# A change to a kernel

A Trainium2 kernel in raw Bass. Each change is traced through the code before it is run; then its result is given, and at the end why.

## The inputs

From the reference program:

~~~python
D_MODEL = 1024
BATCH = 1
SEQ = 256
DEPTH = 2
ROPE_THETA = 10000.0
NORM_EPS = 1e-6
NEG_INF = -1e30
FORCED_SCORE = 1e4
MLSTM_HEADS = 4
MLSTM_DH = D_MODEL // 8
MLSTM_W = MLSTM_HEADS * MLSTM_DH
MLSTM_CHUNK = 64
MLSTM_CONV = 4
MLSTM_GATE_CAP = 15.0
MOBA_HEADS = 4
MOBA_DH = D_MODEL // 8
MOBA_W = MOBA_HEADS * MOBA_DH
MOBA_BLOCK = 256
MOBA_TOPK = 3
MOBA_QCHUNK = 16
EVEN_SPLITS = (2 * MLSTM_W, 3 * MLSTM_W, 4 * MLSTM_W, 4 * MLSTM_W + 2 * MLSTM_HEADS,
               4 * MLSTM_W + 2 * MLSTM_HEADS + MOBA_W, 4 * MLSTM_W + 2 * MLSTM_HEADS + 2 * MOBA_W)
EVEN_IN = 4 * MLSTM_W + 2 * MLSTM_HEADS + 3 * MOBA_W
NSA_HEADS = 8
NSA_GROUPS = 2
NSA_REP = NSA_HEADS // NSA_GROUPS
NSA_DH = D_MODEL // 8
NSA_W = NSA_HEADS * NSA_DH
NSA_KV_W = NSA_GROUPS * NSA_DH
CMP_LEN = 32
CMP_STRIDE = 16
CMP_HIDDEN = 256
SEL_BLOCK = 64
SEL_TOPN = 8
WINDOW = 512
NSA_QCHUNK = 32
ODD_IN = NSA_W + 6 * NSA_KV_W + 3 * NSA_HEADS
MOE_GROUPS = 4
MOE_EXPERTS_PER_GROUP = 4
~~~

The reference program's inputs, by name, type and shape:

~~~text
x: float32 [1, 256, 1024]
mix_norm_0: float32 [1024]
w_in_0: float32 [1024, 3592]
mlstm_conv_0: float32 [4, 1024]
mlstm_gate_b_0: float32 [8]
mlstm_head_norm_0: float32 [512]
w_out_0: float32 [1024, 1024]
ffn_norm_0: float32 [1024]
router_group_0: float32 [1024, 4]
router_group_b_0: float32 [4]
router_expert_0: float32 [1024, 16]
router_expert_b_0: float32 [16]
moe_w1_0: float32 [16, 1024, 256]
moe_w3_0: float32 [16, 1024, 256]
moe_w2_0: float32 [16, 256, 1024]
mix_norm_1: float32 [1024]
w_in_1: float32 [1024, 2584]
nsa_cmp_pos_1: float32 [2, 32, 128]
nsa_cmp_k1_1: float32 [4096, 256]
nsa_cmp_k2_1: float32 [256, 128]
nsa_cmp_v1_1: float32 [4096, 256]
nsa_cmp_v2_1: float32 [256, 128]
w_out_1: float32 [1024, 1024]
ffn_norm_1: float32 [1024]
router_group_1: float32 [1024, 4]
router_group_b_1: float32 [4]
router_expert_1: float32 [1024, 16]
router_expert_b_1: float32 [16]
moe_w1_1: float32 [16, 1024, 256]
moe_w3_1: float32 [16, 1024, 256]
moe_w2_1: float32 [16, 256, 1024]
final_norm: float32 [1024]
~~~

## The kernel

This version passes the check below. Parts that the changes do not touch are left out, as marked.

~~~python
import concourse.bass as bass
from concourse import mybir
from contextlib import ExitStack
P = 128
T = 256
TT = T // P
D = 1024
KD = D // P
DH = 128
SCALE = float(DH) ** -0.5
EPS = 1e-6
NEG = -1e30
MH = 4
GATE_CAP = 15.0
# ... lines 15 to 19 left out
GROUPS, PER_GROUP = 4, 4
EXPERTS = GROUPS * PER_GROUP
HID = D // 4
CAP = 64
LOGITS = GROUPS + EXPERTS
# ... lines 25 to 29 left out
BANK = 512
# ... lines 31 to 41 left out
class Jobs:
    def __init__(self, filled, emptied):
        self.filled_sem, self.emptied_sem = filled, emptied
        self.n_filled, self.n_emptied = [0] * 8, [0] * 8
        self.last = [None] * 8
        self.at = {}
        self.next = 0
    def plan(self, name, emptied=None, bank=None):
        if bank is None:
            bank = self.next
        self.next = (bank + 1) % 8
        self.n_filled[bank] += 1
        if emptied is None:
            self.n_emptied[bank] += 1
            emptied = (self.emptied_sem[bank], self.n_emptied[bank])
        self.at[name] = dict(bank=bank, filled=(self.filled_sem[bank], self.n_filled[bank]), emptied=emptied,
                             before=self.last[bank])
        self.last[bank] = emptied
def hybrid_kernel(nc, A, out):
# ... lines 61 to 67 left out
    with ctx:
# ... lines 69 to 75 left out
        xT = sb("xT", [P, KD, T])
# ... lines 77 to 85 left out
        router_g = [sb(f"router_g{i}", [P, KD, GROUPS]) for i in range(2)]
        router_e = [sb(f"router_e{i}", [P, KD, EXPERTS]) for i in range(2)]
        router_w = [sb(f"router_w{i}", [P, KD, LOGITS]) for i in range(2)]
# ... lines 89 to 92 left out
        arena = sb("arena", [P, ARENA])
        def C(name, rows=P):
            a, n = CONST_COLS[name]
            return const[0:rows, a:a + n]
        ident = C("ident")
        top = [0]
        def view(n, shape=None, parts=P, at=None):
            if at is None:
                at = top[0]
                top[0] += n
                assert top[0] <= ARENA, top[0]
            a = arena[0:parts, at:at + n]
            if shape is None:
                return a
            names = "abcd"[:len(shape)]
            return a.rearrange(f"p ({' '.join(names)}) -> p {' '.join(names)}", **dict(zip(names, shape)))
        yT = view(KD * T, (KD, T))
        NPROB, NPT = 4, 3
        probs = [view(384) for _ in range(NPROB)]
        probsT = [view(384) for _ in range(NPT)]
# ... lines 113 to 116 left out
        mark = top[0]
        qkT = view(8 * T, (8, T))
        rope_raw = view(8 * T, (8, T))
        rope_out = view(8 * T, (8, T))
        rope_cos = [hs[:, 0, i * 2 * T:(i + 1) * 2 * T] for i in range(2)]
        rope_sin = [hs[:, 1, i * 2 * T:(i + 1) * 2 * T] for i in range(2)]
        v_ext = view(TT * MH * (DH + 1), (TT, MH, DH + 1))
        v_b = view(TT * MH * DH, (TT, MH * DH))
        og = view(TT * MH * DH, (TT, MH * DH))
# ... lines 126 to 136 stand in the diff
        e16 = [view(TT * EXPERTS, (TT, EXPERTS)) for _ in range(5)]
        t1 = [view(TT) for _ in range(10)]
        rexp = [g4[1], t1[6]]
        posm = view(TT * EXPERTS, (TT, EXPERTS))
        comb = view(TT * EXPERTS, (TT, EXPERTS))
        sel = view(TT * EXPERTS, (TT, EXPERTS))
        pick = [view(TT * S2, (TT, S2)) for _ in range(2)]
        wpick = [view(TT * S2, (TT, S2)) for _ in range(2)]
        xg = [view(KD * S2, (KD, S2)) for _ in range(2)]
        silu_t = view(HID)
        hdn = view(HID)
        turned = [view(HID + T) for _ in range(2)]
# ... lines 149 to 157 left out
        probsT1 = probsT + [view(384)]
# ... lines 159 to 183 left out
        ones_set, bias_scaled = sem("ones_set"), sem("bias_scaled")
        conv_seeded, qk_ready = sem("conv_seeded"), sem("qk_ready")
        cos_done, rope_ready = sem("cos_done"), sem("rope_ready")
        og_ready = sem("og_ready")
        tanh_done, logf_done, nm_ready, expnm_ready, m_ready = (sem("tanh_done"), sem("logf_done"), sem("nm_ready"),
                                                                sem("expnm_ready"), sem("m_ready"))
        arg_ready, decay_ready = sem("arg_ready"), sem("decay_ready")
        lstm_sq, denom_sq, lstm_rstd, lstm_y = sem("lstm_sq"), sem("denom_sq"), sem("lstm_rstd"), sem("lstm_y")
# ... lines 192 to 206 left out
        more_done = [sem(f"more_done{i}") for i in range(2)]
        more_base = [sem(f"more_base{i}") for i in range(2)]
        router_packed, out_stored = sem("router_packed"), sem("out_stored")
        w_in_0 = A["w_in_0"].rearrange("(p k) n -> p k n", k=KD)
# ... lines 211 to 219 stand in the diff
              + [("rope", i, 256 * i) for i in range(4)]
              + [("rope", 4, QW + 2 * KW), ("rope", 5, QW + 4 * KW)]
              + [("vsw", 0, QW + 3 * KW), ("vsw", 1, QW + 5 * KW)])
        N_Z0, N_Z1, N_MOE = len(Z0), len(Z1), 3 * EXPERTS
# ... lines 224 to 236 left out
        jobs = Jobs(bank_filled, bank_emptied)
        def plan_norm(n):
            for j in range(4):
                jobs.plan(("x", n, j))
        def plan_out(layer):
            for i in range(4):
                jobs.plan(("o", layer, i), emptied=(h_updated, 4 * layer + i + 1))
# ... lines 244 to 273 stand in the diff
            for j in range(4):
                jobs.plan(("x", n, j), bank=j)
            jobs.plan(("logits", layer), bank=2)
            jobs.plan(("pos", layer), bank=3)
# ... lines 278 to 281 left out
        Z1_ORDER = [("z", 0), ("z", 1), ("z", 2), ("cmp1", 0), ("cmp1", 1), ("fold", 0), ("fold", 1),
                    ("z", 3), ("swap", 0), ("kcmp",), ("vcmp",), ("z", 4), ("swap", 1), ("z", 5), ("swap", 2),
                    ("z", 6), ("swap", 3), ("cS",), ("z", 7), ("swap", 4), ("gate1",), ("swap", 5), ("z", 8),
                    ("aS", 0), ("aS", 1), ("z", 9)]
# ... lines 286 to 294 left out
        for hd in range(NH + 1):
# ... lines 296 to 308 left out
        def open_bank(pe, name):
            if jobs.at[name]["before"] is not None:
                pe.wait_ge(*jobs.at[name]["before"])
            return bank(name)
        def fill(ins, name):
            ins.then_inc(jobs.at[name]["filled"][0], 1)
        def wait_filled(eng, name):
            eng.wait_ge(*jobs.at[name]["filled"])
            return bank(name)
        def emptied(ins, name):
            ins.then_inc(jobs.at[name]["emptied"][0], 1)
        def wait_emptied(eng, name):
            eng.wait_ge(*jobs.at[name]["emptied"])
        def mm(o, lhsT, rhs, first=True, last=True):
            return nc.tensor.matmul(o, lhsT, rhs, start=first, stop=last)
        def flip(o, i):
            n = i.shape[0]
            return nc.tensor.transpose(o, i, ident[0:n, 0:n])
# ... lines 327 to 350 left out
        def _(sp):
# ... lines 352 to 360 left out
            def wait_used(n):
# ... lines 362 to 369 left out
                if name[0] == "z":
                    sp.wait_ge(*jobs.at[("z", layer, i)]["filled"])
                elif name[0] == "o":
                    if i < 3:
                        sp.wait_ge(wout_used, 3 * layer + i + 1)
                    else:
                        sp.wait_ge(*jobs.at[("o", layer, 3)]["filled"])
                elif name == "cmp":
                    if i % 4 < 3:
                        sp.wait_ge(cmp_used, 3 * (i // 4) + i % 4 + 1)
                    else:
                        sp.wait_ge(*jobs.at[("cmp1", i // 4)]["filled"])
# ... lines 382 to 446 left out
            for i in range(N_Z0):
                load_z(0, i)
                if i == 0:
                    sp.dma_start(w_gate0[:, :, :], w_in_0[:, :, 4 * W0:4 * W0 + 2 * MH]).then_inc(gate0_loaded, 16)
# ... lines 451 to 477 left out
        def _(pool):
            steps = [0]
            def step(ins):
                steps[0] += 1
                ins.then_inc(pool_step, 1)
                pool.wait_ge(pool_step, steps[0])
            nc.gpsimd.memset(v_ext[:, :, :, DH:DH + 1], 1.0).then_inc(ones_set, 1)
            nc.gpsimd.memset(row[5], 1.0).then_inc(ones_set, 1)
# ... lines 486 to 490 left out
                nc.gpsimd.tensor_tensor(rstd[:, n, :], rstd[:, n, :], C("power")[:, 0:TT], ALU.pow)\
                    .then_inc(rstd_ready, 1)
            def rope(layer, i, raw, cosd):
                z = [k for k, zz in enumerate((Z0, Z1)[layer]) if zz[0] == "rope"][i]
                wait_emptied(pool, ("z", layer, z))
                done = 4 * layer + i
                if i >= 2:
                    pool.wait_ge(rope_ready, done - 1)
                c = C("cos").unsqueeze(1).to_broadcast([P, 2, T])
                nc.gpsimd.tensor_tensor(cosd[i % 2].rearrange("p (a b) -> p a b", a=2), raw, c, ALU.mult)\
                    .then_inc(cos_done, 1)
            norm(0)
            pool.wait_ge(gate0_loaded, 16 * N_GATE0)
# ... lines 504 to 515 stand in the diff
                g = head_gain[:, 256 * i:256 * i + 256].unsqueeze(1).to_broadcast([P, TT, 256])
                nc.gpsimd.tensor_tensor(o, o, g, ALU.mult).then_inc(og_ready, 1)
            def normalise(layer, u):
                _, _, _, gate = unit(layer, u)
                k = useq(layer, u)
                pool.wait_ge(arec_ready, k)
                p = probs[u % NPROB]
                for t, (a, b) in enumerate(((0, 128), (128, 384))):
                    ins = nc.gpsimd.tensor_scalar(p[:, a:b], p[:, a:b], arec[:, u % NPROB, t:t + 1],
                                                  1.0 if gate is None else gate[t], ALU.mult, ALU.mult)
# ... lines 526 to 534 stand in the diff
                nc.gpsimd.memset(blocks[kv][:, :, NG * NCMP:QUARTER], 0.0).then_inc(pads_zeroed, 1)
            for i in range(6):
                raw = q_raw[:, 2 * i:2 * i + 2, :] if i < 4 else kk_raw[:, 2 * i - 8:2 * i - 6, :]
                rope(1, i, raw, rope_cos)
# ... lines 539 to 543 left out
        def _(act):
            steps = [0]
            def step(ins):
                steps[0] += 1
                ins.then_inc(act_step, 1)
                act.wait_ge(act_step, steps[0])
# ... lines 550 to 552 left out
            def norm(n):
# ... lines 554 to 557 left out
                nc.scalar.activation(hs[:, 0, :], h[:, 0, :], ACT.Copy, scale=rstd[:, n, 0:1]).then_inc(hsA_ready, 1)
            def norm_evac(n):
# ... lines 560 to 563 left out
                for j in (1, 3):
                    b = wait_filled(act, ("x", n, j))
                    for k in (2 * j, 2 * j + 1):
                        a = (k - 2 * j) * T
                        ins = nc.scalar.activation(xT[:, k, :], b[:, a:a + T], ACT.Copy, scale=norm_gain[:, n, k:k + 1])
                    emptied(ins, ("x", n, j))
            def copy_out(dst, name, src=None):
                b = wait_filled(act, name)
                emptied(nc.scalar.activation(dst, b if src is None else src(b), ACT.Copy), name)
            norm(0)
            norm_evac(0)
            b = wait_filled(act, "gate0")
            act.wait_ge(bias_scaled, 1)
            for i in range(2):
# ... lines 578 to 583 stand in the diff
                for k in (2 * i, 2 * i + 1):
                    a = (k - 2 * i) * T
                    tap = cols[:, (CONV - 1) * 8 + k:(CONV - 1) * 8 + k + 1]
                    ins = nc.scalar.activation(qkT[:, k, :], b[:, a:a + T], ACT.Copy, scale=tap)
                ins.then_inc(conv_seeded, 1)
            def conv_silu(i):
                wait_emptied(act, ("z", 0, i))
                nc.scalar.activation(qkT[:, 2 * i:2 * i + 2, :], qkT[:, 2 * i:2 * i + 2, :], ACT.Silu)\
                    .then_inc(qk_ready, 1)
            for i in range(4):
# ... lines 594 to 623 stand in the diff
                p = probs[u % NPROB]
                for t, (a, b) in enumerate(((0, 128), (128, 384))):
                    ins = nc.scalar.activation(p[:, a:b], p[:, a:b], ACT.Exp, bias=abias[:, u % NPROB, t:t + 1],
                                               scale=SCALE, accum_out=asum[:, u % NPROB, t:t + 1])
                ins.then_inc(aexp_done, 1)
            def lstm_decay(hd):
                act.wait_ge(arg_ready, hd + 1)
                nc.scalar.activation(arg[hd % 2], arg[hd % 2], ACT.Exp).then_inc(decay_ready, 1)
            def lstm_num(hd):
                b = wait_filled(act, ("mN", hd))
                if hd:
                    act.wait_ge(lstm_sq, hd)
                for t in range(TT):
                    c = t * (DH + 1)
                    nc.scalar.activation(junk[t], b[:, c:c + DH], ACT.Square,
# ... lines 639 to 653 stand in the diff
                for i in range(2):
                    act.wait_ge(r_exp_in, 2 * layer + i + 1)
                    a = rexp[i]
                    nc.scalar.activation(a, a, ACT.Exp).then_inc(r_exp_out, 1)
# ... lines 658 to 703 left out
            nc.scalar.activation(pc, pc, ACT.Exp, scale=SCALE).then_inc(pc_exp_out, 1)
# ... lines 705 to 727 left out
        def _(vec):
            steps = [0]
            def step(ins):
                steps[0] += 1
                ins.then_inc(vec_step, 1)
                vec.wait_ge(vec_step, steps[0])
            V = nc.vector
            def norm(n):
                vec.wait_ge(rstd_ready, n + 1)
                V.tensor_scalar(hs[:, 1, :], h[:, 1, :], rstd[:, n, 1:2], None, ALU.mult).then_inc(hsV_ready, 1)
# ... lines 738 to 747 left out
            def swap(layer, i):
                b = wait_filled(vec, ("swap", layer, i))
                s = C("sin").unsqueeze(1).to_broadcast([P, 2, T])
                sn = rope_sin[i % 2]
                emptied(V.tensor_tensor(sn.rearrange("p (a b) -> p a b", a=2), b.rearrange("p (a b) -> p a b", a=2), s,
                                        ALU.mult), ("swap", layer, i))
                wait_emptied(vec, ("swap", layer, i))
                vec.wait_ge(cos_done, 4 * layer + i + 1)
                if layer == 0:
                    dst = rope_out[:, 2 * i:2 * i + 2, :]
                else:
                    dst = q_rot[:, 2 * i:2 * i + 2, :] if i < 4 else kk_rot[:, 2 * i - 8:2 * i - 6, :]
                V.tensor_tensor(dst.rearrange("p a b -> p (a b)"), sn, rope_cos[i % 2], ALU.add).then_inc(rope_ready, 1)
            def scores(layer, u):
                k, r = useq(layer, u), u % NPROB
                b = wait_filled(vec, ("aS", layer, u))
                if u >= NPROB:
                    vec.wait_ge(*jobs.at[("aT", layer, u - NPROB)]["filled"])
                for t, (a, z) in enumerate(((0, 128), (128, 384))):
                    ins = V.tensor_tensor_reduce(out=probs[r][:, a:z], in0=b[:, a:z], in1=C("mask_ts")[:, a:z],
                                                 scale=1.0, scalar=-3e38, op0=ALU.add, op1=ALU.max,
                                                 accum_out=amax[:, r, t:t + 1])
                emptied(ins, ("aS", layer, u))
                wait_emptied(vec, ("aS", layer, u))
                V.tensor_scalar(abias[:, r, :], amax[:, r, :], -SCALE, None, ALU.mult).then_inc(abias_ready, 1)
            def sums(layer, u):
                k, r = useq(layer, u), u % NPROB
                vec.wait_ge(aexp_done, k)
                V.reciprocal(arec[:, r, :], asum[:, r, :]).then_inc(arec_ready, 1)
            norm(0)
# ... lines 778 to 784 stand in the diff
                    s = CONV - 1 - j
                    for k in (2 * i, 2 * i + 1):
                        a = (k - 2 * i) * T
                        ins = V.scalar_tensor_tensor(out=qkT[:, k, s:T], in0=b[:, a:a + T - s],
                                                     scalar=cols[:, j * 8 + k:j * 8 + k + 1], in1=qkT[:, k, s:T],
                                                     op0=ALU.mult, op1=ALU.add)
                        if j:
                            ins.then_inc(vec_step, 1)
                            steps[0] += 1
# ... lines 794 to 813 stand in the diff
                V.scalar_tensor_tensor(out=arg[hd % 2][:, 0:T], in0=C("mask_sT"), scalar=acols[:, 0, hd:hd + 1],
                                       in1=b[:, a:a + T], op0=ALU.add, op1=ALU.subtract)
                V.scalar_tensor_tensor(out=arg[hd % 2][:, T:384], in0=C("mask_sT")[:, 0:P],
                                       scalar=acols[:, 1, hd:hd + 1], in1=b[:, a + P:a + T],
                                       op0=ALU.add, op1=ALU.subtract).then_inc(arg_ready, 1)
            def lstm_weights(hd):
                b = wait_filled(vec, ("mS", hd))
                vec.wait_ge(decay_ready, hd + 1)
                if hd >= 2:
# ... lines 823 to 833 stand in the diff
            step(V.scalar_tensor_tensor(out=th[1], in0=den, scalar=-1.0, in1=den, op0=ALU.mult, op1=ALU.max))
            step(V.tensor_tensor(th[1], th[1], acols[:, 2:4, :], ALU.max))
# ... lines 836 to 841 stand in the diff
            for hd in range(MH):
                for t in range(TT):
                    o = og[:, t, hd * DH:(hd + 1) * DH]
                    ins = V.scalar_tensor_tensor(out=o, in0=num[:, t, hd, 0:DH],
                                                 scalar=small0[:, 5, t * MH + hd:t * MH + hd + 1], in1=o,
                                                 op0=ALU.mult, op1=ALU.mult)
                if hd % 2:
                    ins.then_inc(lstm_y, 1)
            b = wait_filled(vec, ("yt", 0))
            emptied(V.tensor_copy(yT[:, 0:2, :].rearrange("p a b -> p (a b)"), b), ("yt", 0))
            def add_out(layer):
                for i in range(4):
                    b = wait_filled(vec, ("o", layer, i))
                    piece = h[:, i // 2, (i % 2) * BANK:(i % 2 + 1) * BANK]
                    V.tensor_tensor(piece, b, piece, ALU.add).then_inc(h_updated, 1)
            add_out(0)
            def moe(layer):
# ... lines 859 to 865 left out
                bias = router_b[layer][:, :].unsqueeze(1).to_broadcast([P, TT, LOGITS])
# ... lines 867 to 869 left out
                gmax, gsum, gw, m1, m2, wm, dif, w1, w2, _ = t1
# ... lines 871 to 877 left out
                V.tensor_tensor(g4[1], gl, wide(gmax, GROUPS), ALU.subtract).then_inc(r_exp_in, 1)
# ... lines 879 to 888 left out
                V.tensor_tensor(sel, e16[1], e16[2], ALU.add).then_inc(sel_ready, 1)
                V.tensor_tensor(dif, m2, m1, ALU.subtract).then_inc(r_exp_in, 1)
# ... lines 891 to 930 left out
                V.scalar_tensor_tensor(out=count_i[layer][0:1, 0:1], in0=cf[0:1, 0:1], scalar=3.0 * CAP,
                                       in1=cf[0:1, 2:3], op0=ALU.is_gt, op1=ALU.add).then_inc(count_ready, 1)
# ... lines 933 to 952 left out
                with vec.If(nx > 0):
                    vec.wait_ge(scattered, PAIRS * (layer + 1))
                    with vec.Fori(0, nx) as r:
                        V.tensor_scalar(posm, posm, -float(CAP), None, ALU.add).then_inc(more_base[layer], 1)
# ... lines 957 to 988 left out
            add = C("cmp_add").rearrange("p (t n) -> p t n", t=TT)
# ... lines 990 to 1000 left out
            V.tensor_tensor(pcr, pcr, per_head(s0), ALU.subtract).then_inc(pc_exp_in, 1)
# ... lines 1002 to 1012 left out
            V.tensor_tensor(pcr, pcr, per_head(s2), ALU.mult).then_inc(pc_ready, 1)
# ... lines 1014 to 1017 left out
            for hd in range(NH):
# ... lines 1019 to 1021 left out
                b = wait_filled(vec, ("aT", 1, 2 * hd + 1))
                emptied(V.tensor_copy(probsT1[(2 * hd + 1) % 4], b[:, 0:384]), ("aT", 1, 2 * hd + 1))
# ... lines 1024 to 1029 left out
            for t in range(TT):
                if t == 0:
                    vec.wait_ge(h_copiedA, 2)
                V.scalar_tensor_tensor(out=h[:, t, :], in0=h[:, t, :], scalar=rstd[:, NX - 1, t:t + 1],
                                       in1=final_gain[:, :], op0=ALU.mult, op1=ALU.mult).then_inc(h_copiedV, 1)
        @block.tensor
        def _(pe):
# ... lines 1037 to 1053 left out
            def project(layer, i, natural):
                n = z_load(layer, i)
                name = ("z", layer, i)
                wait_slot(n)
                w = slot(n, KD)
                b = open_bank(pe, name)
                for c in range(2):
                    for k in range(KD):
                        if natural:
                            ins = mm(b[:, c * 256:c * 256 + 256], xT[:, k, c * P:(c + 1) * P], w[:, k, :],
                                     k == 0, k == KD - 1)
                        else:
                            ins = mm(b[:, c * T:(c + 1) * T], w[:, k, c * P:(c + 1) * P], xT[:, k, :],
                                     k == 0, k == KD - 1)
                fill(ins, name)
            def swap(layer, i):
                Z = (Z0, Z1)[layer]
                z = [k for k, zz in enumerate(Z) if zz[0] == "rope"][i]
                wait_emptied(pe, ("z", layer, z))
                if layer == 0:
                    raw = rope_raw[:, 2 * i:2 * i + 2, :]
                else:
                    raw = q_raw[:, 2 * i:2 * i + 2, :] if i < 4 else kk_raw[:, 2 * i - 8:2 * i - 6, :]
                b = open_bank(pe, ("swap", layer, i))
                fill(mm(b, C("swap"), raw.rearrange("p a b -> p (a b)")), ("swap", layer, i))
            def attn_scores(layer, u):
                q, k, _, _ = unit(layer, u)
                b = open_bank(pe, ("aS", layer, u))
                mm(b[:, 0:P], q[:, 0:P], k[:, 0:P])
                fill(mm(b[:, P:384], q[:, P:T], k[:, 0:T]), ("aS", layer, u))
            def attn_flip(layer, u):
                pe.wait_ge(aprob_ready, useq(layer, u))
                b = open_bank(pe, ("aT", layer, u))
                for i in range(3):
                    ins = flip(b[:, i * P:(i + 1) * P], probs[u % NPROB][:, i * P:(i + 1) * P])
                fill(ins, ("aT", layer, u))
# ... lines 1090 to 1096 stand in the diff
                for j in range(4):
                    n = FIRST[f"o{layer}"] + j
                    wait_slot(n)
                    w = slot(n, 2)
                    for i in range(4):
                        t, half = i // 2, i % 2
                        b = open_bank(pe, ("o", layer, i)) if j == 0 else bank(("o", layer, i))
                        for k in range(2):
                            ins = mm(b, yT[:, 2 * j + k, t * P:(t + 1) * P], w[:, k, half * BANK:(half + 1) * BANK],
                                     j == 0 and k == 0, j == 3 and k == 1)
                        if j == 3:
                            fill(ins, ("o", layer, i))
# ... lines 1109 to 1113 left out
            b = open_bank(pe, "cols")
            fill(flip(b[:, 0:96], cols_raw[:, :]), "cols")
            wait_xT(0)
            pe.wait_ge(gate0_loaded, 16 * N_GATE0)
            pe.wait_ge(const_loaded, 16)
            b = open_bank(pe, "gate0")
            for i in range(2):
                for k in range(KD):
# ... lines 1122 to 1181 stand in the diff
                wait_emptied(pe, ("yt", i))
            out_proj(0)
            def moe(layer):
                n0 = FIRST[f"moe{layer}"]
                b0 = PAIRS * layer
                norm(1 + 2 * layer)
                def seed(i):
                    if BEFORE_ACC[layer][4 + i] is not None:
                        pe.wait_ge(*BEFORE_ACC[layer][4 + i])
                    mm(bank_ap(4 + i), ident, h[:, i // 2, (i % 2) * BANK:(i % 2 + 1) * BANK])
# ... lines 1192 to 1194 left out
                pe.wait_ge(router_packed, layer + 1)
# ... lines 1196 to 1289 left out
                with pe.If(nx > 0):
                    mm(bank_ap(2)[:, 0:EXPERTS], C("ones"), sel[:, 0, :]).then_inc(more_pe[layer], 1)
# ... lines 1292 to 1306 left out
                    mm(bank_ap(2)[:, 0:EXPERTS], C("ones"), sel[:, 0, :]).then_inc(more_done[layer], 1)
# ... lines 1308 to 1362 left out
            for kind, *i in Z1_ORDER:
# ... lines 1364 to 1379 left out
                elif i[0] == 0:
                    pe.wait_ge(rope_ready, 10)
# ... lines 1382 to 1411 left out
            for hd in range(NH):
                wait_emptied(pe, ("aO", 1, hd))
# ... lines 1414 to 1463 left out
~~~

## The check

Each version is built for the chip and then run in the instruction-level simulator with its race detector on. The run must end, and the outputs must be finite and agree with the reference within bounds. A version can fail by a data race, a semaphore race, a deadlock, NaN or inf, wrong values, a read of memory that it has not written, or a refusal by the build. The simulator fills memory that was never written with NaN and refuses most reads of bytes that still belong to an earlier tile.

## Change 1, to the kernel above

~~~diff
--- before.py
+++ after.py
@@ -126,11 +126,13 @@
         rows0 = [view(2 * T, parts=MH) for _ in range(2)]
         row = [view(T, parts=MH) for _ in range(6)]
         acols = view(16, (4, MH))
-        arg = [xT[:, 2 * i:2 * i + 2, :].rearrange("p a b -> p (a b)")[:, 0:384] for i in range(2)]
-        lstm_pT = [xT[:, 4 + 2 * i:6 + 2 * i, :].rearrange("p a b -> p (a b)")[:, 0:384] for i in range(2)]
-        junk = [xT[:, 2 * i + 1, T - DH:T] for i in range(TT)]
+        _lstm = rope_out.rearrange("p a b -> p (a b)")
+        arg = [_lstm[:, 384 * i:384 * (i + 1)] for i in range(2)]
+        lstm_pT = [_lstm[:, 384 * (2 + i):384 * (3 + i)] for i in range(2)]
+        junk = [_lstm[:, 384 * 4 + DH * i:384 * 4 + DH * (i + 1)] for i in range(TT)]
+        probsT0 = probsT + [xT[:, 0:2, :].rearrange("p a b -> p (a b)")[:, 0:384]]
         small0 = view(64, (8, 8))
-        num = view(TT * MH * (DH + 1), (TT, MH, DH + 1), at=mark + 8 * T * 1)
+        num = view(TT * MH * (DH + 1), (TT, MH, DH + 1), at=0)
         top[0] = mark
         lg = view(TT * LOGITS, (TT, LOGITS))
         g4 = [view(TT * GROUPS, (TT, GROUPS)) for _ in range(3)]
@@ -211,9 +213,9 @@
         w_in_1 = A["w_in_1"].rearrange("(p k) n -> p k n", k=KD)
         W0 = MH * DH
         Z0 = ([("qk", i, 256 * i) for i in range(4)]
+              + [("vm", i, 2 * W0 + 256 * i) for i in range(2)]
               + [("rope", i, 4 * W0 + 2 * MH + 256 * i) for i in range(4)]
               + [("om", i, 3 * W0 + 256 * i) for i in range(2)]
-              + [("vm", i, 2 * W0 + 256 * i) for i in range(2)]
               + [("vb", i, 6 * W0 + 2 * MH + 256 * i) for i in range(2)])
         QW, KW = NH * DH, NG * DH
         Z1 = ([("cmp", 0, QW), ("cmp", 1, QW + KW)]
@@ -244,30 +246,21 @@
         plan_norm(0)
         jobs.plan("cols")
         jobs.plan("gate0")
-        Z0_ORDER = []
-        for i, z in enumerate(Z0):
-            Z0_ORDER.append(("z", i))
-            if z[0] == "rope" and z[1] >= 1:
-                Z0_ORDER.append(("swap", z[1] - 1))
-            if z[0] == "om" and z[1] == 0:
-                Z0_ORDER.append(("swap", 3))
-        for kind, i in Z0_ORDER:
-            jobs.plan((kind, 0, i))
-        jobs.plan("acols")
-        for hd in range(MH):
-            if hd % 2 == 0:
-                jobs.plan(("mB", hd // 2), emptied=(arg_ready, hd + 2))
-            jobs.plan(("mS", hd))
-            jobs.plan(("aS", 0, hd))
-            if hd >= 1:
-                jobs.plan(("mN", hd - 1), emptied=(lstm_sq, hd))
-                jobs.plan(("aT", 0, hd - 1))
-                jobs.plan(("aO", 0, hd - 1))
-        jobs.plan(("mN", MH - 1), emptied=(lstm_sq, MH))
-        jobs.plan(("aT", 0, MH - 1))
-        jobs.plan(("aO", 0, MH - 1))
-        for i in range(2):
-            jobs.plan(("yt", i))
+        Z0_ORDER = [("z", 0), ("acols",), ("z", 1), ("z", 2), ("z", 3), ("z", 4), ("mB", 0), ("z", 5),
+                    ("mS", 0), ("mS", 1), ("z", 6), ("mN", 0), ("mN", 1), ("mB", 1), ("mS", 2), ("mS", 3),
+                    ("z", 7), ("mN", 2), ("mN", 3), ("z", 8), ("swap", 0), ("swap", 1), ("z", 9), ("swap", 2),
+                    ("z", 10), ("swap", 3), ("z", 11), ("aS", 0), ("aS", 1), ("z", 12), ("aS", 2), ("aS", 3),
+                    ("aT", 0), ("aT", 1), ("z", 13), ("aT", 2), ("aT", 3), ("yt", 0), ("yt", 1),
+                    ("aO", 0), ("aO", 1), ("aO", 2), ("aO", 3)]
+        for kind, *i in Z0_ORDER:
+            if kind in ("z", "swap", "aS", "aT", "aO"):
+                jobs.plan((kind, 0, *i))
+            elif kind == "mB":
+                jobs.plan((kind, *i), emptied=(arg_ready, 2 * i[0] + 2))
+            elif kind == "mN":
+                jobs.plan((kind, *i), emptied=(lstm_sq, i[0] + 1))
+            else:
+                jobs.plan((kind, *i) if i else kind)
         plan_out(0)
         def plan_moe(layer):
             n = 1 + 2 * layer
@@ -504,12 +497,14 @@
             nc.gpsimd.tensor_scalar(gate_bias[:, :], gate_bias[:, :], 1.0 / GATE_CAP, 1.0, ALU.mult,
                                     ALU.mult).then_inc(bias_scaled, 1)
             pool.wait_ge(const_loaded, 16)
-            for i in range(4):
+            for i in range(2):
+                rope(0, i, rope_raw[:, 2 * i:2 * i + 2, :], rope_cos)
+            pool.wait_ge(denom_sq, 1)
+            step(nc.gpsimd.tensor_scalar(small0[:, 3, :], small0[:, 3, :], 1.0 / DH, EPS, ALU.mult, ALU.add))
+            nc.gpsimd.tensor_tensor(small0[:, 4, :], small0[:, 3, :], C("power"), ALU.pow).then_inc(lstm_rstd, 1)
+            for i in range(2, 4):
                 rope(0, i, rope_raw[:, 2 * i:2 * i + 2, :], rope_cos)
             pool.wait_ge(small_loaded, 16 * N_SMALL)
-            for i in range(2):
-                nc.gpsimd.tensor_copy(router_w[i][:, :, 0:GROUPS], router_g[i][:, :, :])
-                nc.gpsimd.tensor_copy(router_w[i][:, :, GROUPS:LOGITS], router_e[i][:, :, :]).then_inc(router_packed, 1)
             for i in range(2):
                 wait_emptied(pool, ("z", 0, [k for k, z in enumerate(Z0) if z[0] == "om"][i]))
                 o = og[:, :, 256 * i:256 * i + 256]
@@ -526,9 +521,9 @@
                 ins.then_inc(aprob_ready, 1)
             for u in range(MH):
                 normalise(0, u)
-            pool.wait_ge(denom_sq, 1)
-            step(nc.gpsimd.tensor_scalar(small0[:, 3, :], small0[:, 3, :], 1.0 / DH, EPS, ALU.mult, ALU.add))
-            nc.gpsimd.tensor_tensor(small0[:, 4, :], small0[:, 3, :], C("power"), ALU.pow).then_inc(lstm_rstd, 1)
+            for i in range(2):
+                nc.gpsimd.tensor_copy(router_w[i][:, :, 0:GROUPS], router_g[i][:, :, :])
+                nc.gpsimd.tensor_copy(router_w[i][:, :, GROUPS:LOGITS], router_e[i][:, :, :]).then_inc(router_packed, 1)
             norm(1)
             norm(2)
             for kv in range(2):
@@ -578,6 +573,11 @@
                 ins = nc.scalar.activation(rows0[0][:, i * T:(i + 1) * T], b[0:MH, i * T:(i + 1) * T], ACT.Tanh,
                                            bias=gate_bias[:, i:i + 1], scale=1.0 / GATE_CAP)
             emptied(ins, "gate0")
+            wait_emptied(act, "gate0")
+            step(nc.scalar.activation(rows0[1][:, 0:T], rows0[0][:, T:2 * T], ACT.Exp, scale=-GATE_CAP))
+            nc.scalar.activation(rows0[1][:, T:2 * T], rows0[1][:, 0:T], ACT.Ln, bias=1.0).then_inc(logf_done, 1)
+            act.wait_ge(nm_ready, 1)
+            nc.scalar.activation(row[4], row[3], ACT.Exp).then_inc(expnm_ready, 1)
             wait_emptied(act, "cols")
             def conv_seed(i):
                 b = wait_filled(act, ("z", 0, i))
@@ -594,30 +594,22 @@
                 conv_seed(i)
                 if i >= 1:
                     conv_silu(i - 1)
-            for k, (kind, i, _) in enumerate(Z0):
-                name = ("z", 0, k)
-                if kind == "rope":
-                    copy_out(rope_raw[:, 2 * i:2 * i + 2, :].rearrange("p a b -> p (a b)"), name)
-                    if i == 0:
-                        conv_silu(3)
-                elif kind == "om":
-                    b = wait_filled(act, name)
-                    o = og[:, :, 256 * i:256 * i + 256]
-                    act_ins = nc.scalar.activation(o, b.rearrange("p (t n) -> p t n", t=TT), ACT.Sigmoid)
-                    emptied(act_ins, name)
-                    if i == 1:
-                        step(nc.scalar.activation(rows0[1][:, 0:T], rows0[0][:, T:2 * T], ACT.Exp, scale=-GATE_CAP))
-                        nc.scalar.activation(rows0[1][:, T:2 * T], rows0[1][:, 0:T], ACT.Ln, bias=1.0)\
-                            .then_inc(logf_done, 1)
-                elif kind == "vm":
-                    if i == 0:
-                        act.wait_ge(ones_set, 2)
-                        act.wait_ge(nm_ready, 1)
-                        nc.scalar.activation(row[4], row[3], ACT.Exp).then_inc(expnm_ready, 1)
-                    copy_out(v_ext[:, :, 2 * i:2 * i + 2, 0:DH], name,
-                             lambda b: b.rearrange("p (t a e) -> p t a e", t=TT, a=2))
-                elif kind == "vb":
-                    copy_out(v_b[:, :, 256 * i:256 * i + 256], name, lambda b: b.rearrange("p (t n) -> p t n", t=TT))
+            conv_silu(3)
+            def piece(kind, i):
+                return ("z", 0, [k for k, z in enumerate(Z0) if z[0] == kind][i])
+            def copy_vm(i):
+                if i == 0:
+                    act.wait_ge(ones_set, 2)
+                copy_out(v_ext[:, :, 2 * i:2 * i + 2, 0:DH], piece("vm", i),
+                         lambda b: b.rearrange("p (t a e) -> p t a e", t=TT, a=2))
+            def copy_vb(i):
+                copy_out(v_b[:, :, 256 * i:256 * i + 256], piece("vb", i), lambda b: b.rearrange("p (t n) -> p t n", t=TT))
+            def copy_rope(i):
+                copy_out(rope_raw[:, 2 * i:2 * i + 2, :].rearrange("p a b -> p (a b)"), piece("rope", i))
+            def output_gate(i):
+                b = wait_filled(act, piece("om", i))
+                emptied(nc.scalar.activation(og[:, :, 256 * i:256 * i + 256], b.rearrange("p (t n) -> p t n", t=TT),
+                                             ACT.Sigmoid), piece("om", i))
             def attn_exp(layer, u):
                 k = useq(layer, u)
                 act.wait_ge(abias_ready, k)
@@ -639,15 +631,35 @@
                                          accum_out=small0[:, 0, t * MH + hd:t * MH + hd + 1])
                 nc.scalar.activation(num[:, :, hd, :], b[:, 0:TT * (DH + 1)].rearrange("p (t e) -> p t e", t=TT),
                                      ACT.Copy).then_inc(lstm_sq, 1)
-            for hd in range(MH + 1):
-                if hd < MH:
-                    lstm_decay(hd)
-                    attn_exp(0, hd)
-                if hd >= 1:
-                    copy_out(probsT[(hd - 1) % NPT], ("aT", 0, hd - 1), lambda b: b[:, 0:384])
-                    lstm_num(hd - 1)
-                    copy_out(yT[:, MH + hd - 1, :], ("aO", 0, hd - 1), lambda b: b[:, 0:T])
+            copy_vm(0)
+            lstm_decay(0)
+            lstm_decay(1)
+            copy_vm(1)
+            copy_rope(0)
+            lstm_num(0)
+            lstm_num(1)
+            lstm_decay(2)
+            lstm_decay(3)
+            copy_rope(1)
+            lstm_num(2)
+            lstm_num(3)
+            copy_rope(2)
+            copy_rope(3)
+            output_gate(0)
+            output_gate(1)
+            attn_exp(0, 0)
+            attn_exp(0, 1)
+            copy_vb(0)
+            attn_exp(0, 2)
+            attn_exp(0, 3)
+            for u in range(2):
+                copy_out(probsT0[u], ("aT", 0, u), lambda b: b[:, 0:384])
+            copy_vb(1)
+            for u in range(2, MH):
+                copy_out(probsT0[u], ("aT", 0, u), lambda b: b[:, 0:384])
             copy_out(yT[:, 2:4, :].rearrange("p a b -> p (a b)"), ("yt", 1))
+            for hd in range(MH):
+                copy_out(yT[:, MH + hd, :], ("aO", 0, hd), lambda b: b[:, 0:T])
             def moe(layer):
                 norm(1 + 2 * layer)
                 norm_evac(1 + 2 * layer)
@@ -778,7 +790,20 @@
             b = wait_filled(vec, "cols")
             emptied(V.tensor_copy(cols[:, :], b[:, 0:96]), "cols")
             wait_emptied(vec, "cols")
+            neg_f, a_row, m_row, nm_row, _, one_row = row
+            vec.wait_ge(logf_done, 1)
+            vec.wait_ge(ones_set, 2)
+            step(V.tensor_tensor_scan(neg_f, one_row, rows0[1][:, T:2 * T], 0.0, ALU.mult, ALU.add))
+            step(V.scalar_tensor_tensor(out=a_row, in0=rows0[0][:, 0:T], scalar=GATE_CAP, in1=neg_f,
+                                        op0=ALU.mult, op1=ALU.add))
+            V.tensor_tensor_scan(m_row, a_row, a_row, 0.0, ALU.max, ALU.max).then_inc(m_ready, 1)
+            vec.wait_ge(m_ready, 1)
+            V.tensor_tensor(nm_row, neg_f, m_row, ALU.subtract).then_inc(nm_ready, 1)
             for i in range(4):
+                if i == 1:
+                    b = wait_filled(vec, "acols")
+                    emptied(V.tensor_copy(acols.rearrange("p a b -> p (a b)"), b[:, 0:16]), "acols")
+                    wait_emptied(vec, "acols")
                 vec.wait_ge(conv_seeded, i + 1)
                 b = bank(("z", 0, i))
                 for j in range(CONV - 2, -1, -1):
@@ -794,20 +819,6 @@
                     if j:
                         vec.wait_ge(vec_step, steps[0])
                 emptied(ins, ("z", 0, i))
-            for i in range(4):
-                swap(0, i)
-            neg_f, a_row, m_row, nm_row, _, one_row = row
-            vec.wait_ge(logf_done, 1)
-            vec.wait_ge(ones_set, 2)
-            step(V.tensor_tensor_scan(neg_f, one_row, rows0[1][:, T:2 * T], 0.0, ALU.mult, ALU.add))
-            step(V.scalar_tensor_tensor(out=a_row, in0=rows0[0][:, 0:T], scalar=GATE_CAP, in1=neg_f,
-                                        op0=ALU.mult, op1=ALU.add))
-            V.tensor_tensor_scan(m_row, a_row, a_row, 0.0, ALU.max, ALU.max).then_inc(m_ready, 1)
-            vec.wait_ge(m_ready, 1)
-            V.tensor_tensor(nm_row, neg_f, m_row, ALU.subtract).then_inc(nm_ready, 1)
-            b = wait_filled(vec, "acols")
-            emptied(V.tensor_copy(acols.rearrange("p a b -> p (a b)"), b[:, 0:16]), "acols")
-            wait_emptied(vec, "acols")
             def lstm_arg(hd):
                 b = wait_filled(vec, ("mB", hd // 2))
                 a = (hd % 2) * T
@@ -823,11 +834,11 @@
                     vec.wait_ge(*jobs.at[("mN", hd - 2)]["filled"])
                 emptied(V.scalar_tensor_tensor(out=lstm_pT[hd % 2], in0=b[:, 0:384], scalar=SCALE, in1=arg[hd % 2],
                                                op0=ALU.mult, op1=ALU.mult), ("mS", hd))
-            for hd in range(MH):
+            for hd in (0, 2):
                 lstm_arg(hd)
-                scores(0, hd)
+                lstm_arg(hd + 1)
                 lstm_weights(hd)
-                sums(0, hd)
+                lstm_weights(hd + 1)
             vec.wait_ge(lstm_sq, MH)
             den = num[:, :, :, DH]
             th = [small0[:, i, :].rearrange("p (t h) -> p t h", t=TT) for i in range(8)]
@@ -836,6 +847,13 @@
             step(V.reciprocal(small0[:, 2, :], small0[:, 1, :]))
             step(V.tensor_tensor(small0[:, 3, :], small0[:, 0, :], small0[:, 2, :], ALU.mult))
             V.tensor_tensor(small0[:, 3, :], small0[:, 3, :], small0[:, 2, :], ALU.mult).then_inc(denom_sq, 1)
+            for i in range(4):
+                swap(0, i)
+            for u in (0, 2):
+                scores(0, u)
+                scores(0, u + 1)
+                sums(0, u)
+                sums(0, u + 1)
             vec.wait_ge(lstm_rstd, 1)
             step(V.tensor_tensor(small0[:, 5, :], small0[:, 4, :], small0[:, 2, :], ALU.mult))
             vec.wait_ge(og_ready, 2)
@@ -1090,7 +1108,7 @@
             def attn_values(b, layer, u, first, last):
                 wait_emptied(pe, ("aT", layer, u))
                 _, _, v, _ = unit(layer, u)
-                pT = probsT1[u % 4] if layer else probsT[u % NPT]
+                pT = (probsT0, probsT1)[layer][u % 4]
                 mm(b[:, 0:T], v[0], pT[:, 0:T], first, False)
                 return mm(b[:, P:T], v[1], pT[:, T:384], False, last)
             def out_proj(layer):
@@ -1122,60 +1140,74 @@
                     ins = mm(b[0:MH, i * T:(i + 1) * T], w_gate0[:, k, i * MH:(i + 1) * MH], xT[:, k, :],
                              k == 0, k == KD - 1)
             fill(ins, "gate0")
-            for kind, i in Z0_ORDER:
-                if kind == "z":
-                    project(0, i, Z0[i][0] in ("om", "vm", "vb"))
-                else:
-                    swap(0, i)
-            pe.wait_ge(m_ready, 1)
-            pe.wait_ge(expnm_ready, 1)
-            b = open_bank(pe, "acols")
-            for i, r in enumerate((row[1], row[4])):
-                for t in range(TT):
-                    c = (2 * i + t) * MH
-                    ins = flip(b[:, c:c + MH], r[:, t * P:(t + 1) * P])
-            fill(ins, "acols")
-            for i in range(4):
-                pe.wait_ge(qk_ready, i + 1)
+            def columns():
+                pe.wait_ge(m_ready, 1)
+                pe.wait_ge(expnm_ready, 1)
+                b = open_bank(pe, "acols")
+                for i, r in enumerate((row[1], row[4])):
+                    for t in range(TT):
+                        c = (2 * i + t) * MH
+                        ins = flip(b[:, c:c + MH], r[:, t * P:(t + 1) * P])
+                fill(ins, "acols")
+            def lstm_maxima(i):
+                b = open_bank(pe, ("mB", i))
+                for a in range(2):
+                    hd = 2 * i + a
+                    ins = mm(b[:, a * T:(a + 1) * T], C("head_row", MH)[:, hd * P:(hd + 1) * P], row[2])
+                fill(ins, ("mB", i))
+            def lstm_scores(hd):
+                if hd == 0:
+                    pe.wait_ge(qk_ready, 4)
+                b = open_bank(pe, ("mS", hd))
+                q, k = qkT[:, hd, :], qkT[:, MH + hd, :]
+                mm(b[:, 0:T], k[:, 0:P], q)
+                fill(mm(b[:, T:384], k[:, P:T], q[:, P:T]), ("mS", hd))
             def lstm_values(hd):
                 wait_emptied(pe, ("mS", hd))
+                if hd == 0:
+                    for i in range(2):
+                        wait_emptied(pe, ("z", 0, [k for k, z in enumerate(Z0) if z[0] == "vm"][i]))
                 b = open_bank(pe, ("mN", hd))
                 w = lstm_pT[hd % 2]
                 E1 = DH + 1
                 mm(b[:, 0:E1], w[:, 0:P], v_ext[:, 0, hd, :])
                 mm(b[:, E1:2 * E1], w[:, P:T], v_ext[:, 0, hd, :], True, False)
                 fill(mm(b[:, E1:2 * E1], w[:, T:384], v_ext[:, 1, hd, :], False, True), ("mN", hd))
-            def head_out(hd):
-                lstm_values(hd)
-                attn_flip(0, hd)
-                b = open_bank(pe, ("aO", 0, hd))
-                fill(attn_values(b, 0, hd, True, True), ("aO", 0, hd))
-            pe.wait_ge(rope_ready, 4)
-            for i, z in enumerate(Z0):
-                if z[0] in ("vm", "vb"):
-                    wait_emptied(pe, ("z", 0, i))
-            for hd in range(MH):
-                if hd % 2 == 0:
-                    b = open_bank(pe, ("mB", hd // 2))
-                    for i in range(2):
-                        ins = mm(b[:, i * T:(i + 1) * T], C("head_row", MH)[:, (hd + i) * P:(hd + i + 1) * P], row[2])
-                    fill(ins, ("mB", hd // 2))
-                b = open_bank(pe, ("mS", hd))
-                q, k = qkT[:, hd, :], qkT[:, MH + hd, :]
-                mm(b[:, 0:T], k[:, 0:P], q)
-                fill(mm(b[:, T:384], k[:, P:T], q[:, P:T]), ("mS", hd))
-                attn_scores(0, hd)
-                if hd >= 1:
-                    head_out(hd - 1)
-            head_out(MH - 1)
-            for i in range(2):
-                pe.wait_ge(lstm_y, i + 1)
+            def lstm_turn(i):
+                pe.wait_ge(lstm_y, 2)
                 b = open_bank(pe, ("yt", i))
                 for a in range(2):
                     for t in range(TT):
                         hd = 2 * i + a
                         ins = flip(b[:, a * T + t * P:a * T + (t + 1) * P], og[:, t, hd * DH:(hd + 1) * DH])
                 fill(ins, ("yt", i))
+            for kind, *i in Z0_ORDER:
+                if kind == "z":
+                    project(0, *i, Z0[i[0]][0] in ("om", "vm", "vb"))
+                elif kind == "acols":
+                    columns()
+                elif kind == "mB":
+                    lstm_maxima(*i)
+                elif kind == "mS":
+                    lstm_scores(*i)
+                elif kind == "mN":
+                    lstm_values(*i)
+                elif kind == "swap":
+                    swap(0, *i)
+                elif kind == "aS":
+                    if i[0] == 0:
+                        pe.wait_ge(rope_ready, 4)
+                    attn_scores(0, *i)
+                elif kind == "aT":
+                    attn_flip(0, *i)
+                elif kind == "yt":
+                    lstm_turn(*i)
+                else:
+                    if i[0] == 0:
+                        for a in range(2):
+                            wait_emptied(pe, ("z", 0, [k for k, z in enumerate(Z0) if z[0] == "vb"][a]))
+                    b = open_bank(pe, ("aO", 0, *i))
+                    fill(attn_values(b, 0, *i, True, True), ("aO", 0, *i))
             for hd in range(MH):
                 wait_emptied(pe, ("aO", 0, hd))
             for i in range(2):
~~~

### Trace

1. The hunks in order.
 - Views: `arg`, `lstm_pT`, `junk` move from `xT` to `rope_out`. `probsT0` gains a fourth slot in `xT`. `num` goes from the `rope_raw` columns to arena column 0.
 - `Z0`: the two `vm` pieces move ahead of `rope`.
 - Bank plan: a flat `Z0_ORDER` of `z`, `acols`, `mB`, `mS`, `mN`, `swap`, `aS`, `aT`, `yt`, `aO`.
 - Pool: the `denom_sq` work goes between ropes 1 and 2, and the router packing goes after `normalise`.
 - ACT: the gate chain moves up, and the copies and exponentials are written out in line.
 - Vector: the scans go before the convolutions, `acols` at i == 1, the mLSTM heads in pairs, then swaps and scores.
 - PE: `attn_values` uses `probsT0`, and one loop walks `Z0_ORDER`.

2. Sizes. `_lstm` has 8·256 = 2048 columns. `arg` takes 0..768, `lstm_pT` 768..1536, `junk` 1536..1792, so all fit without overlap. `num` has 2·4·129 = 1032 columns at 0, so it covers `yT` chunks 0 to 3 and the first 8 columns of chunk 4. `at=` leaves `top` alone, so the arena does not grow.

3. Banks by hand: norm x 0-3, cols 4, gate0 5, z0 6, acols 7, z1 0, z2 1, z3 2, z4 3, mB0 4, z5 5, mS0 6, mS1 7, z6 0, mN0 1, mN1 2, mB1 3, mS2 4, mS3 5, z7 6, mN2 7, mN3 0, z8 1, swap0 2, swap1 3, z9 4, swap2 5, z10 6, swap3 7, z11 0, aS0 1, aS1 2, z12 3, aS2 4, aS3 5, aT0 6, aT1 7, z13 0, aT2 1, aT3 2, yt0 3, yt1 4, aO0..3 on 5, 6, 7, 0. Then o0..3 take 1 to 4. Each `open_bank` waits for the previous holder, with mB through (arg_ready, 2 or 4) and mN through (lstm_sq, hd+1). Each of those counters is raised by one engine.

4. Does the early gate chain lock up? ACT: tanh, `wait_emptied(act, "gate0")`, Exp under `step`, Ln → `logf_done`, then `act.wait_ge(nm_ready, 1)`. Vector has already copied `cols`; it waits for `logf_done` and `ones_set` 2, scans, and raises `m_ready` and `nm_ready`. Pool's memsets come first in its stream. ACT then raises `expnm_ready`, and PE, after z0, runs `columns()`. Vector's i = 0 convolution needs only z0 and ACT's first seed. At i = 1 it waits for acols, which PE issues right after z0 and before z1. No cycle. The new same-engine read of the tanh row is closed by the gate0 wait.

5. First mLSTM pair. PE: z4, mB0, z5, mS0, mS1, z6, mN0. `lstm_scores(0)` waits for `qk_ready` 4, raised by `conv_silu(3)`. Vector does arg0, arg1 (raising `arg_ready` to 2), then weights 0 after `decay_ready` 1. ACT is at `copy_vm(0)` (z4, filled), decay 0, decay 1, `copy_vm(1)`. mN0 waits for mS0 emptied and both vm pieces emptied; all can happen. The ones column of `v_ext` is ordered too: ACT waits for `ones_set` 2 before the copy whose completion PE waits for.

6. Second pair. mB1 in bank 3 needs z4 emptied. arg2 overwrites `arg[0]`: its wait is mB1 filled, and PE issues that after mN0 and mN1, which waited for mS0 and mS1 emptied, so weights 0 and 1 have read it. weights 2 overwrites `lstm_pT[0]` after mN0 filled, weights 3 after mN1 filled. ACT does num 0, num 1, then decay 2 and 3, so decay 2 is not behind anything that needs it. mN3 in bank 0 needs z6 emptied, by `copy_rope(0)`, earlier on ACT. Closed.

7. Can `swap` overwrite mLSTM buffers still in use in `rope_out`? Before the swaps vector runs `vec.wait_ge(lstm_sq, MH)`. The fourth `lstm_sq` is on the Copy after ACT's Squares into `junk`, and ACT had waited for mN3 filled, so PE's reads of `lstm_pT` are over. `arg` is last read by vector's own weights 3, whose completion PE waited for before mN3. The new alias is ordered.

8. Pool and the ropes. Ropes 0 and 1 need z6 and z7 emptied. Pool then waits for `denom_sq`, which vector raises before its swaps. swap(0,0) needs `cos_done` 1 and swap(0,1) needs 2, both present. Rope 2 waits for `rope_ready` 1, rope 3 for 2, and vector's swap 2 needs `cos_done` 3. PE's swap 2 needs z8 emptied, by `copy_rope(2)`, after num 3. This runs through. `small0[:, 3]` passes vector → pool by `denom_sq`, and row 4 returns by `lstm_rstd`.

9. Attention trips. aS0 waits for `rope_ready` 4. Vector: scores 0, 1, sums 0, 1. ACT: exp 0, exp 1, `copy_vb(0)`, exp 2, 3, while PE issues z12 between aS1 and aS2. aT0 (bank 6) needs z10 emptied, by `output_gate(0)`; z13 needs z11. Pool's `normalise` follows the two `og` products, whose om pieces were emptied before exp 0. ACT copies aT0, aT1, then z13, then aT2, aT3, matching PE's order. No lock.

10. `probsT0[3]` lies in `xT[:, 0:2]`. Could it overwrite the input of a pending projection? ACT writes it after `wait_filled` of aT3, and z13, the last layer-0 projection, is before it on PE. The Trainium skill's TensorE page says matmuls start and complete in program order, so the reads are done. The next writers of `xT` are the norm(1) evacuations, which wait for PE fills issued after aO3. Closed.

11. `num` under `yT`. Vector writes `yT[:, 0:2]` after yt0 filled; ACT writes chunks 2:4 after yt1. Both turns have `pe.wait_ge(lstm_y, 2)`, raised by vector's last product (hd 3, t 1), so every `num` read precedes. The 8 columns in chunk 4 are written by ACT's aO0 copy, which follows its yt1 wait. The stronger wait of 2 covers the overlap.

12. The tail. o0..3 open after aT2, aT3, yt0, yt1 emptied. `router_packed` still reaches 1 and 2 before PE's waits. Later banks restart from fixed `bank=j`, `bank=2`, `bank=3`. Piece indices are looked up by kind in `Z0`, and qk stays 0..3. `FIRST`, `z_load` and most of the rest of the loading code are left out; nothing printed of that code fixes a position of the moved pieces.

13. Weighing: no fault found on any traced path. The riskiest new access is the write of `yT` over `num`, closed by `pe.wait_ge(lstm_y, 2)`; next is `rope_out`, closed by `vec.wait_ge(lstm_sq, MH)`. The forecast is a pass, with some doubt for the unprinted lines.

Verdict before the run: it passes the check (chance of passing: 86 in 100).

### Result

The version passed the check.

## Why change 1 passed

A near version failed with a data race:

~~~text
RaceCondition: Single-core race (core 0)
WRITE(arena) without proper synchronization with prior op READ(arena) which is DVE instruction #90, but this WRITE is only synchronized with DVE instructions through #89.
Prior Instruction I-1168 : DVE TensorScalarPtr out=[dt.float32@arena_set+13224:[[16768, 128], [1, 128]]] in=[dt.float32@arena_set+258:[[16768, 128], [1, 128]], dt.float32@arena_set+16610:[[16768, 128], [1, 1]], dt.float32@arena_set+13224:[[16768, 128], [1, 128]]] op0=AluOpType.mult reverse0=False op1=AluOpType.mult reverse1=False apply_transpose=False is_tensor_scalar_addr=False is_scalar_tensor_tensor=True is_tensor_tensor_scan=False negate_second_output=False 
[cut]
~~~

From that version to this one:

~~~diff
--- before.py
+++ after.py
@@ -1175,5 +1175,5 @@
                 fill(mm(b[:, E1:2 * E1], w[:, T:384], v_ext[:, 1, hd, :], False, True), ("mN", hd))
             def lstm_turn(i):
-                pe.wait_ge(lstm_y, i + 1)
+                pe.wait_ge(lstm_y, 2)
                 b = open_bank(pe, ("yt", i))
                 for a in range(2):
~~~

The riskiest spot is `num = view(..., at=0)`: it has 2·4·129 = 1032 columns and now lies under `yT` (chunks 0 to 3 and 8 columns of chunk 4). In the kernel before the change it lay at `mark + 8 * T * 1`, clear of `yT`, so `pe.wait_ge(lstm_y, i + 1)` was enough there.

Vector's products read `num`, and `lstm_y` reaches 1 after hd 1, t 1 and 2 after hd 3, t 1. In the near version the first turn starts at `lstm_y` 1, so its `("yt", 0)` fill vouches only for the reads of heads 0 and 1. The message fits: the prior read, DVE #90, is a TensorScalarPtr at arena offset 258 = 2·129, which is `num[:, 0, 2, 0:DH]`; the write is ordered only through #89. The part of the message shown here does not print the writer. It is likely `V.tensor_copy(yT[:, 0:2, :]...)`, which covers columns 0 to 511; the ACT copy of chunks 2:4 starts at 512.

`pe.wait_ge(lstm_y, 2)` makes both fills follow the last `num` read. The deciding rule, from the message, is that a compute instruction's write needs synchronization with an earlier compute instruction's read of the same bytes, even where, as is likely here, both are on one engine. Running the near version on a chip: not run.

The trace in hindsight. The forecast was right. Step 11 decided it: the `yT` writes over `num` come after yt fills that wait for `lstm_y` 2. The recount agrees: 1032 columns, the bank list through o3, and the `lstm_pT` range 768..1536. Step 10's last link, the `xT` writers of norm(1), and step 12's loading positions rested on left-out lines. The pass settles both for the simulator. Step 11 did not say that vector's own copy of yt0 is the one that the wait of 2 protects.

To carry over. When a buffer is moved under an output that is written piece by piece, check that each piece's wait covers all reads of the moved buffer that the piece overlaps, including reads by the writing engine itself.
